# A change to a kernel

A Trainium2 kernel in Tile. Each change is traced through the code before it is run; then its result is given, and at the end why.

## The inputs

From the reference program:

~~~python
D_MODEL = 1024
BATCH = 1
SEQ = 1024
DEPTH = 1
GRID_W = 64
CTX_LEN = 256
DA_HEADS = 4
DA_HEAD_DIM = 64
DA_V_DIM = 2 * DA_HEAD_DIM
DA_WIDTH = DA_HEADS * DA_V_DIM
HG_HEADS = 4
HG_HEAD_DIM = 128
HG_WIDTH = HG_HEADS * HG_HEAD_DIM
MIX_WIDTH = DA_WIDTH + HG_WIDTH
IN_WIDTH = 3 * DA_WIDTH + 5 * HG_WIDTH
SPLITS = (DA_WIDTH, 2 * DA_WIDTH, 3 * DA_WIDTH, 3 * DA_WIDTH + HG_WIDTH,
          3 * DA_WIDTH + 2 * HG_WIDTH, 3 * DA_WIDTH + 3 * HG_WIDTH, 3 * DA_WIDTH + 4 * HG_WIDTH)
CTX_KV_END = 3 * DA_WIDTH + 3 * HG_WIDTH
CTX_SPLITS = (DA_WIDTH, 2 * DA_WIDTH, 2 * DA_WIDTH + HG_WIDTH, 2 * DA_WIDTH + 2 * HG_WIDTH)
CHUNK = 64
Q_BLOCK = 128
N_EXPERTS = 16
CAPACITY_FACTOR = 2
EXPERT_FF = 1024
ROPE_THETA = 10000.0
NORM_EPS = 1e-6
kernel_name = "hybrid_diffattn_hgrn2_ecmoe_dit_layer"
_drawn_inputs = setup_inputs
def setup_inputs(seed: int = 0) -> dict:
    key = jax.random.key(seed)
    ks = jax.random.split(key, 24)
    D = D_MODEL
    def nrm(k, shape, scale):
        return jax.random.normal(k, shape, jnp.float32) * scale
    return {
        "x": nrm(ks[0], (BATCH, SEQ, D), 1.0),
        "c": nrm(ks[1], (BATCH, D), 1.0),
        "ctx": nrm(ks[2], (BATCH, CTX_LEN, D), 1.0),
        "c_ctx": nrm(ks[3], (D,), 1.0),
        "w_ada": nrm(ks[4], (DEPTH, D, 6 * D), 0.5 * D ** -0.5),
        "b_ada": nrm(ks[5], (DEPTH, 6 * D), 0.02),
        "norm_pre_mix": 1.0 + nrm(ks[6], (DEPTH, D), 0.05),
        "norm_post_mix": 1.0 + nrm(ks[7], (DEPTH, D), 0.05),
        "norm_pre_ffn": 1.0 + nrm(ks[8], (DEPTH, D), 0.05),
        "norm_post_ffn": 1.0 + nrm(ks[9], (DEPTH, D), 0.05),
        "w_in": nrm(ks[10], (DEPTH, D, IN_WIDTH), D ** -0.5),
        "da_lambda_q1": nrm(ks[11], (DEPTH, DA_HEAD_DIM), 0.1),
        "da_lambda_k1": nrm(ks[12], (DEPTH, DA_HEAD_DIM), 0.1),
        "da_lambda_q2": nrm(ks[13], (DEPTH, DA_HEAD_DIM), 0.1),
        "da_lambda_k2": nrm(ks[14], (DEPTH, DA_HEAD_DIM), 0.1),
        "da_subln": 1.0 + nrm(ks[15], (DEPTH, DA_V_DIM), 0.05),
        "hg_lower_bound": nrm(ks[16], (DEPTH + 1, 2, HG_WIDTH), 0.5),
        "hg_norm": 1.0 + nrm(ks[17], (DEPTH, HG_HEAD_DIM), 0.05),
        "w_out": nrm(ks[18], (DEPTH, MIX_WIDTH, D), MIX_WIDTH ** -0.5),
        "w_router": nrm(ks[19], (DEPTH, D, N_EXPERTS), D ** -0.5),
        "w_gate": nrm(ks[20], (DEPTH, N_EXPERTS, D, EXPERT_FF), D ** -0.5),
        "w_up": nrm(ks[21], (DEPTH, N_EXPERTS, D, EXPERT_FF), D ** -0.5),
        "w_down": nrm(ks[22], (DEPTH, N_EXPERTS, EXPERT_FF, D), EXPERT_FF ** -0.5),
    }
def setup_inputs(seed=0):
    import zlib
    import numpy as np
    out = dict(_drawn_inputs(seed))
    spreads = {}
    factors = {'norm_post_ffn': 3.816,
     'da_lambda_k1': 2.731,
     'da_lambda_q2': 3.598,
     'da_lambda_k2': 4.412,
     'da_subln': 2.896}
    for name, (base, spread) in spreads.items():
        noise = np.random.default_rng([zlib.crc32(name.encode()), seed]).standard_normal(out[name].shape)
        drawn = base * np.exp(spread * noise) if base else spread * noise
        out[name] = jnp.asarray(drawn.astype(out[name].dtype))
    for name, factor in factors.items():
        out[name] = (out[name] * factor).astype(out[name].dtype)
    return out
~~~

## The kernel

This version passes the check below. Parts that the changes do not touch are left out, as marked.

~~~python
import math
from contextlib import ExitStack
import numpy as np
import concourse.bass as bass
from concourse import mybir
from concourse._compat import with_exitstack
F32 = mybir.dt.float32
F32R = mybir.dt.float32r
BF = mybir.dt.bfloat16
I32 = mybir.dt.int32
U16 = mybir.dt.uint16
U8 = mybir.dt.uint8
AF = mybir.ActivationFunctionType
OP = mybir.AluOpType
# ... lines 15 to 17 left out
D = 1024
T = 1024
TC = 256
TA = T + TC
# ... lines 22 to 27 left out
def shape_constants():
# ... lines 29 to 36 left out
    t = np.arange(T)
# ... lines 38 to 41 left out
    c["k_cos"] = np.ascontiguousarray(np.tile(np.cos(ang).T, (2, 1)))
    c["k_sin"] = np.ascontiguousarray(np.tile((np.sin(ang) * sign).T, (2, 1)))
# ... lines 44 to 49 left out
    return c
def weave(main, back):
    n, m = len(main), len(back)
    j = 0
    for i, f in enumerate(main):
        f()
        while j < m and (j + 1) * n <= (i + 1) * m:
            back[j]()
            j += 1
    while j < m:
        back[j]()
        j += 1
@with_exitstack
def layer(ctx: ExitStack, tc, a, out):
    nc = tc.nc
    def pool(name, side=None, **kw):
        st = ExitStack()
        p = st.enter_context(tc.tile_pool(name=name, bufs=1, reuse_waits="tile", **({"side": side} if side else {}), **kw))
        return p, st
    const, const_st = pool("const")
    ctx.enter_context(const_st)
    dram, dram_st = pool("dram", space=DRAM)
    ctx.enter_context(dram_st)
    modrow = dram.tile([4, D], F32, name="modrow")
    h2d = dram.tile([T, D], F32, name="h2d")
    x1d = dram.tile([T, D], F32, name="x1d")
    fd = dram.tile([T, D], F32, name="fd")
    cvec = const.tile([128, KT, 2], F32, name="cvec")
    nc.sync.dma_start(cvec[:, :, 0], a["c"].rearrange("o (p k) -> (o p) k", k=KT))
    nc.sync.dma_start(cvec[:, :, 1], a["c_ctx"].rearrange("(p k) -> p k", k=KT))
    ident = const.tile([128, 128], F32, name="ident")
    nc.scalar.dma_start(ident, a["k_ident"])
    masks = const.tile([128, len(LEVELS) - 1, 64], U8, name="masks")
    L = const.tile([128, 8, NE], F32, name="L")
# ... lines 84 to 89 stand in the diff
    hg_out, hg_out_st = pool("hg_out")
    outT_hg = [hg_out.tile([128, 4, 512], F32, name=f"outT_hg{b}") for b in range(2)]
    def cut(halves, ts, hs=slice(None)):
        b, t0 = divmod(ts.start, 512)
        return halves[b][:, hs, t0:t0 + ts.stop - ts.start]
    hp, hp_st = pool("hT")
    CH = {1: (512, 512), 0: (0, 512), 2: (1024, 256)}
    h_hi, h_lo = {}, {}
    def h_tiles(c):
        n = CH[c][1]
        h_hi[c] = hp.tile([128, KT, n], F32R, name=f"h_hi{c}")
        h_lo[c] = hp.tile([128, KT, n], F32R, name=f"h_lo{c}")
    h_tiles(1)
    h_tiles(0)
    wp, wp_st = pool("wring")
    pps, pps_st = pool("pps", space=PSUM)
    win = a["w_in"].rearrange("o (k p) n -> (o p) k n", p=128)
    C_Q, C_K, C_V, C_FF, C_FB, C_I, C_HQ, C_HG = [512 * i for i in range(8)]
    class Job:
        def __init__(self, c0, w, chunks, evac):
            self.c0, self.w, self.chunks, self.evac = c0, w, chunks, evac
            self.raw, self.hi, self.lo = [], [], []
        def load(self):
            kk = 1024 // self.w
            for g in range(KT // kk):
                r = wp.tile([128, kk, self.w], F32, name="wraw", bufs=2)
                nc.sync.dma_start(r, win[:, g * kk:(g + 1) * kk, self.c0:self.c0 + self.w])
                self.raw.append(r)
        def split(self):
            kk = 512 // self.w
            for g in range(KT // kk):
                r = self.raw[g // 2][:, (g % 2) * kk:(g % 2 + 1) * kk, :]
                hi = wp.tile([128, kk, self.w], F32R, name="whi", bufs=5)
                lo = wp.tile([128, kk, self.w], F32R, name="wlo", bufs=5)
                nc.scalar.copy(hi, r)
# ... lines 125 to 141 left out
    def unit_N(job, ppool, t, halves=False):
        pp = []
        def half(j):
            def f():
# ... lines 146 to 149 left out
                s = slice(z * 128, (z + 1) * 128)
# ... lines 151 to 162 left out
        return [a, b] if halves else both
# ... lines 164 to 189 left out
    def ev_gate(h, d):
        hd = heads[h]
        def evac(pp, t0, n):
            if not hasattr(hd, "T"):
                hd.T = tvp.tile([128, 2560], F32, name="T", bufs=2)
            if t0 < T:
# ... lines 196 to 198 left out
            nc.scalar.activation(hd.T[:, o:o + n], pp[:, :n], AF.Tanh, scale=0.5)
        return evac
    def ev_q(h):
        hd = heads[h]
        def evac(pp, t0, n):
            if t0 == 0:
                hd.q = hgp.tile([128, T], F32, name="q")
            nc.scalar.copy(hd.q[:, t0:t0 + n], pp[:, :n])
        return evac
    def ev_v(p):
        def evac(pp, t):
            for j in range(2):
# ... lines 211 to 213 left out
                nc.scalar.copy(hd.V[:, t:t + 2, :], pp.rearrange("p (t c) -> p t c", t=2)[:, :, j * 128:(j + 1) * 128])
        return evac
    def ev_g(h):
        def evac(pp, t0, n):
            th = hgp.tile([128, 512], F32, name="gth", tag="o")
            nc.scalar.activation(th, pp[:, :n], AF.Tanh, scale=0.5)
            nc.vector.scalar_tensor_tensor(th, th, 1.0, pp[:, :n], op0=OP.add, op1=OP.mult)
            o = cut(outT_hg, slice(t0, t0 + n), h)
            nc.vector.tensor_mul(o, o, th)
        return evac
    def hgrn_steps(h):
# ... lines 225 to 231 left out
        def init():
            hd.X = hgp.tile([128, 4608], F32, name="X")
            X, Tt = hd.X, hd.T
            for d, sl, o in ((0, slice(0, 1280), 0), (1, slice(1280, 2560), X0 + 1024)):
                j = d * 4 + h
                nc.scalar.activation(X[:, o:o + 1280], Tt[:, sl], AF.Identity, scale=nc1[:, j:j + 1], bias=c1[:, j:j + 1])
                nc.vector.tensor_scalar(Tt[:, sl], Tt[:, sl], c1[:, j:j + 1], c0[:, j:j + 1], op0=OP.mult, op1=OP.add)
            nc.vector.tensor_mul(X[:, X0:X0 + 1024], hd.q, Tt[:, 256:1280])
            nc.vector.tensor_mul(X[:, 1280:2304], hd.q, Tt[:, 1280:2304])
            hd.KM = hgp.tile([128, T], F32, name="KM")
# ... lines 242 to 250 left out
        def diag():
            lv = blocks(hd.KM, lambda t, z: hd.q[:, t * 128 + z * 64:t * 128 + z * 64 + 64])
            hd.C = hgp.tile([128, 8, 64], F32, name="C", tag="kn", bufs=2)
            nc.scalar.copy(hd.C, lv)
# ... lines 255 to 259 left out
        def level(li):
            hh = LEVELS[li]
            def f():
                X = hd.X
                hd.KM = hgp.tile([128, T], F32, name="KM")
                km = pairs(hd.KM, hh)
                nc.scalar.copy(km[:, :, 0, :], pairs(X[:, 256:1280], hh)[:, :, 0, :])
                nc.scalar.copy(km[:, :, 1, :], pairs(X[:, X0 + 1024:X0 + 2048], hh)[:, :, 1, :])
                upd_k(hh)
                if hh < 64:
                    lv = blocks(hd.KM, lambda t, z: qmix(hh, t, z))
                    upd_q(hh)
                    nc.vector.copy_predicated(hd.C, masks[:, li, None, :].to_broadcast([128, 8, 64]), lv)
                else:
# ... lines 274 to 278 left out
                    hd.A = hgp.tile([128, 8, 128], F32, name="A")
                    for z in range(2):
                        p, q = slice(64 * z, 64 * z + 64), slice(64 - 64 * z, 128 - 64 * z)
                        nc.scalar.copy(hd.A[p, :, p], hd.C[p])
                        nc.scalar.copy(hd.A[p, :, q], lv[p])
            return f
        def scale(x0, x1, t0, z, hh):
            v, tt = pairs(hd.X[:, x0:x1], hh), pairs(hd.T[:, t0:t0 + x1 - x0], hh)
            nc.vector.tensor_mul(v[:, :, z, :], v[:, :, z, :],
                                 tt[:, :, 1 - z, 0:1].to_broadcast([128, (x1 - x0) // (2 * hh), hh]))
# ... lines 289 to 291 left out
        def upd_q(hh):
            scale(1280, 2304, 1280, 0, hh)
            scale(X0, X0 + 1024, 256, 1, hh)
            ta = pairs(hd.T, hh)
            nc.vector.tensor_mul(ta[:, :, 0, 0:1], ta[:, :, 0, 0:1], ta[:, :, 1, 0:1])
        def upd_ctx():
            X, Tt = hd.X, hd.T
            nc.vector.tensor_scalar(X[:, 0:128], X[:, 0:128], Tt[:, 128:129], None, op0=OP.mult)
            o = X0 + 2048
            nc.vector.tensor_scalar(X[:, o + 128:o + 256], X[:, o + 128:o + 256], Tt[:, 2304:2305], None, op0=OP.mult)
# ... lines 302 to 308 left out
        def s_init2():
# ... lines 310 to 313 left out
            nc.scalar.copy(hd.S[:, 0, 0, :], lv[:, 0, :])
            nc.scalar.copy(hd.S[:, 1, 7, :], lv[:, 1, :])
        def natural(offs):
            tr = hps.tile([128, 4, 128], F32, name="tr", bufs=2)
            for i, o in enumerate(offs):
                nc.tensor.transpose(tr[:, i, :], hd.X[:, o:o + 128], ident)
            kn = hgp.tile([128, 4, 128], F32, name="kn", bufs=2)
            n = len(offs)
            nc.scalar.copy(kn[:, :n, :], tr[:, :n, :])
            return kn
        def state(d, ts):
# ... lines 325 to 328 left out
            def f2():
# ... lines 330 to 332 left out
                for i, t in enumerate(ts):
                    nt = t + 1 if d == 0 else t - 1
                    tot = OFF_T[d] + t * 128
                    nc.vector.scalar_tensor_tensor(hd.S[:, d, nt, :], hd.S[:, d, t, :], hd.T[:, tot:tot + 1],
                                                   lv[:, i, :], op0=OP.mult, op1=OP.add)
# ... lines 338 to 345 left out
        def outp(b):
            def f1():
                lv = hps.tile([128, 4, 128], F32, name="lv", bufs=3)
                for i in range(4):
                    t = 4 * b + i
                    s = slice(t * 128, (t + 1) * 128)
# ... lines 352 to 361 left out
                nc.vector.tensor_tensor(hd.o, lv, ss[:, 4:8, None].to_broadcast([128, 4, 128]), op=OP.mult)
            def f2():
                tr = hps.tile([128, 4, 128], F32, name="tr", bufs=2)
                for i in range(4):
                    nc.tensor.transpose(tr[:, i, :], hd.o[:, i, :], ident)
                nc.scalar.activation(outT_hg[b][:, h, :], tr.rearrange("p a b -> p (a b)"), AF.Copy,
# ... lines 368 to 372 left out
        for f, n in zip(steps, PAUSES):
# ... lines 374 to 387 left out
    def ev_rope(name, h):
        def evac(pp, t0, n):
            dst, rop, cos, sin = da[name][h], da["rop"], da["cos"], da["sin"]
            if t0 >= T:
                nc.scalar.copy(dst[:, t0:t0 + n], pp[:, :n])
                return
            s = slice(t0, t0 + n)
            sh = rop.tile([128, 512], F32, name="sh", bufs=2)
            nc.vector.stream_shuffle(sh, pp, SWAP)
            nc.vector.tensor_mul(dst[:, s], pp, cos[:, s])
            nc.vector.tensor_mul(sh, sh, sin[:, s])
            nc.vector.tensor_add(dst[:, s], dst[:, s], sh)
        return evac
    def ev_dav(p):
        def evac(pp, t):
            if t == 0:
                daV.append(tvp.tile([128, 10, 256], F32, name="T", bufs=2))
            nc.scalar.copy(daV[p][:, t:t + 2, :], pp.rearrange("p (t c) -> p t c", t=2))
# ... lines 406 to 427 left out
    def load_x(i):
        src, j = tiles[i]
# ... lines 430 to 437 left out
        nc.sync.dma_start(xts[i], a[src].rearrange("o (i p) d -> (o i) p d", p=128)[j])
# ... lines 439 to 444 left out
    silu = const.tile([128, KT, 2], F32, name="silu")
    nc.scalar.activation(silu, cvec, AF.Tanh, scale=0.5)
    nc.vector.scalar_tensor_tensor(silu, silu, 1.0, cvec, op0=OP.add, op1=OP.mult)
    nc.vector.tensor_scalar(silu, silu, 0.5, None, op0=OP.mult)
# ... lines 449 to 460 left out
    cols = const.tile([128, 42], F32, name="cols")
    lbt = const.tile([128, 8], F32, name="lbt")
    c0 = const.tile([128, 8], F32, name="c0")
    c1 = const.tile([128, 8], F32, name="c1")
    nc1 = const.tile([128, 8], F32, name="nc1")
    hgn = const.tile([128, 2], F32, name="hgn")
    lam2 = const.tile([128, 4], F32, name="lam2")
    neglam = const.tile([128, 1], F32, name="neglam")
    def small_vectors():
# ... lines 470 to 475 left out
        nc.vector.tensor_scalar(c0, lbt, 0.25, 0.75, op0=OP.mult, op1=OP.add)
        nc.vector.tensor_scalar(c1, lbt, -0.25, 0.25, op0=OP.mult, op1=OP.add)
        nc.vector.tensor_scalar(nc1, lbt, 0.25, -0.25, op0=OP.mult, op1=OP.add)
        nc.vector.tensor_scalar(hgn[:, 0:1], cols[:, 8:9], 0.5, None, op0=OP.mult)
        nc.vector.tensor_scalar(hgn[:, 1:2], cols[:, 9:10], 0.8, None, op0=OP.mult)
        lamp = st_p.tile([128, 64], F32, name="lamp")
        for i in range(2):
            nc.vector.scalar_tensor_tensor(lamp, lamv[:, 2 * i, :], 1.0, lamv[:, 2 * i + 1, :], op0=OP.mult, op1=OP.mult,
# ... lines 484 to 486 left out
        nc.vector.tensor_scalar(neglam, lam2[:, 2:3], -0.2, None, op0=OP.add)
    sts = {}
    def square_x(i):
        sq = st_p.tile([128, D], BF, name="sq", bufs=1)
        sts[i] = st_p.tile([128, 2], F32, name="st", bufs=4)
        nc.scalar.activation(sq, xts[i], AF.Square, accum_out=sts[i][:, 0:1])
    def scale_x(i):
        st = sts[i]
        rstd_of(st[:, 1:2], st[:, 0:1], D, 1)
        nc.vector.tensor_scalar(xts[i], xts[i], st[:, 1:2], None, op0=OP.mult)
# ... lines 497 to 514 left out
    nc.scalar.copy(mods[:, 0:256], mod_ps[:, 0:256])
# ... lines 516 to 520 left out
    shc = const.tile([128, KT, 2], F32, name="shc")
    scc = const.tile([128, KT, 2], F32, name="scc")
# ... lines 523 to 525 left out
    def both(i):
        return four(cols[:, i:i + 8, None].to_broadcast([128, 8, 2]))
    nc.vector.tensor_tensor(four(scc), mc[:, 1], both(34), op=OP.add)
    nc.vector.scalar_tensor_tensor(four(scc), four(scc), 1.0, both(0), op0=OP.add, op1=OP.mult)
    nc.vector.tensor_tensor(four(shc), mc[:, 0], both(26), op=OP.add)
# ... lines 531 to 543 left out
    def mod_pair(p):
        j = 1 if p == 4 else 0
        zs = slice(p % 2 * 256, p % 2 * 256 + 256)
        hf = [st_p.tile([128, 4, 256], F32, name="hf", bufs=2) for g in range(2)]
        for k in range(KT):
# ... lines 549 to 551 left out
            else:
                nc.vector.tensor_scalar(o, tp, scc[:, k, j:j + 1], shc[:, k, j:j + 1], op0=OP.mult, op1=OP.add)
        for g in range(2):
            ks = slice(4 * g, 4 * g + 4)
            nc.scalar.copy(h_hi[p // 2][:, ks, zs], hf[g])
# ... lines 557 to 564 left out
    u0 = unit_N(jobs[0], pps, 0, halves=True)
# ... lines 566 to 602 left out
    def small(name, n, dt=F32):
        t_ = const.tile([128, n], F32, name=name) if dt == F32 else rop.tile([128, 512], F32, name="cst", tag="row")[:, 0:n]
        nc.gpsimd.dma_start(t_, a[name])
        if dt != F32:
            u_ = const.tile([128, n], dt, name=name + "_c")
# ... lines 608 to 610 left out
    iota = small("k_iota", 128, BF)
    tri = small("k_tri", 128, BF)
    step = small("k_step", 35).rearrange("p (r j) -> p r j", r=5)
    pos = small("k_pos", 16)
    onesb = const.tile([128, 128], BF, name="onesb")
    nc.vector.memset(onesb, 1.0)
    daq = [(qkp if h else qk0).tile([128, T], F32, name=f"daq{h}") for h in range(4)]
    dak = [(qkp if h else qk0).tile([128, TA], F32, name=f"dak{h}") for h in range(4)]
    cos = rop.tile([128, T], F32, name="cos")
    sin = rop.tile([128, T], F32, name="sin")
    nc.scalar.dma_start(cos, a["k_cos"])
    nc.scalar.dma_start(sin, a["k_sin"])
    da.update(q=daq, k=dak, rop=rop, cos=cos, sin=sin)
    onesc = const.tile([128, 1], F32, name="onesc")
    nc.vector.memset(onesc, 1.0)
    acc_t = {}
    def ada_step(m, k):
        c0_ = 2048 + m * 512
        def f():
            aw = rop.tile([128, 512], F32, name="aw2", bufs=3)
            nc.sync.dma_start(aw, adaw[:, k, c0_:c0_ + 512])
            if k == 0:
                acc_t[m] = rop.tile([128, 512], F32, name="acc")
                nc.vector.tensor_scalar(acc_t[m], aw, silu[:, 0, 0:1], None, op0=OP.mult)
            else:
                nc.vector.scalar_tensor_tensor(acc_t[m], aw, silu[:, k, 0:1], acc_t[m], op0=OP.mult, op1=OP.add)
            if k == KT - 1:
                row = rop.tile([1, 512], F32, name="row")
                brow = rop.tile([1, 512], F32, name="brow")
                nc.scalar.dma_start(brow, a["b_ada"][:, c0_:c0_ + 512])
                mp = aps.tile([1, 512], F32, name="mp")
                nc.tensor.matmul(mp, onesc, acc_t[m], start=True, stop=True)
                nc.vector.tensor_add(row, mp, brow)
                hs = slice((m % 2) * 512, (m % 2) * 512 + 512)
                if m // 2 != 1:
                    nw = ("norm_post_mix", None, "norm_pre_ffn", "norm_post_ffn")[m // 2]
                    nc.scalar.dma_start(brow, a[nw][:, hs])
                    nc.vector.scalar_tensor_tensor(row, row, 1.0 if m // 2 == 2 else 0.0, brow, op0=OP.add, op1=OP.mult)
                nc.scalar.dma_start(modrow[m // 2:m // 2 + 1, hs], row)
        return f
    q0, q1, k0, k1, k2 = main[-5:]
    main[-5:] = [q0, k0, q1, k1, k2]
    weave(main[:-6], [ada_step(m, k) for m in range(8) for k in range(KT)])
    weave(main[-6:], [])
    aps_st.close()
    rop_st.close()
    pps_st.close()
    wp_st.close()
    hp_st.close()
    dout, dout_st = pool("da_out")
    outT_da = [dout.tile([128, 4, 512], F32, name=f"outT_da{b}") for b in range(2)]
    atp, atp_st = pool("att")
    atps, atps_st = pool("attps", space=PSUM)
    NK = TA // 128
    class Att:
        pass
    def stage(h):
        st = Att()
# ... lines 669 to 675 stand in the diff
        st.ss = at2["o"].tile([128, 16], F32, name="ss8", bufs=2)
    def prep_first():
# ... lines 678 to 684 stand in the diff
                nc.scalar.activation(Q2[a_, c], q[:, c], AF.Copy, scale=0.125)
                nc.vector.scalar_tensor_tensor(Q2[b_, c], q[:, c], 0.125, Q2[a_, c], op0=OP.mult, op1=OP.subtract)
            query(slice(0, 256))
            nc.scalar.copy(KH[a_, :], k)
            nc.vector.tensor_sub(KL[a_, :], k, KH[a_, :])
            nc.scalar.copy(KH[b_, :], k)
            if m:
                nc.scalar.copy(KL[b_, :], KL[a_, :])
            else:
                nc.vector.tensor_sub(KL[b_, :], k, KH[a_, :])
# ... lines 695 to 700 stand in the diff
    def prep_steps(h):
        b = {}
        QS = [slice(0, 512), slice(512, T)]
        KS = [slice(0, 640), slice(640, TA)]
        def qa(i):
            def f():
                if i == 0:
                    stage(h)
                    b["qh"] = atp.tile([128, T], F32R, name="qh", tag="ph")
                    b["ql"] = atp.tile([128, T], F32R, name="ql", tag="pl")
                nc.scalar.activation(b["qh"][:, QS[i]], daq[h][:, QS[i]], AF.Copy, scale=0.125)
            return f
        def qd(i):
            def f():
                s = QS[i]
                nc.vector.scalar_tensor_tensor(b["ql"][:, s], daq[h][:, s], 0.125, b["qh"][:, s],
# ... lines 717 to 725 stand in the diff
                if i == 0:
                    b["kh"] = atp.tile([128, TA], F32R, name="kh", tag="ph")
                    b["kl"] = atp.tile([128, TA], F32R, name="kl", tag="pl")
                nc.scalar.copy(b["kh"][:, KS[i]], dak[h][:, KS[i]])
            return f
        def kd(i):
            def f():
                s = KS[i]
                nc.vector.tensor_sub(b["kl"][:, s], dak[h][:, s], b["kh"][:, s])
                if i:
# ... lines 736 to 743 stand in the diff
    class Tile:
        def __init__(self, h, i):
            self.st, self.h, self.i, self.e, self.aT = atts[h], h, i, [], []
            self.sm = at2["p"].tile([128, 8], F32, name="sm", bufs=16)
# ... lines 748 to 776 stand in the diff
                self.o = atps.tile([128, 4, 128], F32, name="o")[:, 0, :]
            h = self.h
            for j in range(min(4, NK - 4 * g)):
                k = 4 * g + j
                nc.tensor.matmul(self.o, self.aT[g][:, j, :], daV[h // 2][:, k, (h % 2) * 128:(h % 2) * 128 + 128],
                                 start=(k == 0), stop=(k == NK - 1))
        def output(self):
            st, i = self.st, self.i
            nc.scalar.activation(st.o[:, i, :], self.o, AF.Copy, scale=self.sm[:, 4:5])
            sq = at2["p"].tile([128, 128], F32, name="asq")
            nc.scalar.activation(sq, st.o[:, i, :], AF.Square, accum_out=st.ss[:, i:i + 1])
    def finish_steps(h):
        st = atts[h]
        def f0():
            rstd_of(st.ss[:, 8:16], st.ss[:, 0:8], 128, 8)
        def f1():
            nc.vector.tensor_tensor(st.o, st.o, st.ss[:, 8:16, None].to_broadcast([128, 8, 128]), op=OP.mult)
        def fb(b):
            def f():
                tr = atps.tile([128, 4, 128], F32, name="o")
                for i in range(4):
                    nc.tensor.transpose(tr[:, i, :], st.o[:, 4 * b + i, :], ident)
                nc.scalar.activation(outT_da[b][:, h, :], tr.rearrange("p a b -> p (a b)"), AF.Copy,
                                     scale=hgn[:, 1:2])
            return f
        def none():
            pass
        return [(none, f0), (none, f1), (fb(0), none), (fb(1), none)]
    atts, at2 = {}, {}
    at2["p"], at2["st"] = pool("att2")
    prep_first()
    zero = at2["p"].tile([128, 1, 128], F32, name="zero")
    nc.vector.memset(zero, 0.0)
    LAG = 3
    tiles_ = []
    extra = []
    N_T = 32
    wou = a["w_out"].rearrange("o (k p) n -> (o p) k n", p=128)
    KO = [4, 5, 6, 7, 0, 1, 2, 3]
    wo_raw, wo_hi, wo_lo, wo1 = {}, {}, {}, {}
    def wo_load(k, raw):
        wo_raw[k] = raw
        nc.sync.dma_start(raw, wou[:, k, :])
    REST_TAGS = iter(("KH1", "KL1", "KH1", "KL1", "Q21", "Q21", "ph", "pl"))
    def wo_split(k, p, z, tags=None):
        if z == 0:
            for d, n in ((wo_hi, "wohi"), (wo_lo, "wolo")):
                t = next(tags) if tags else None
                d[k] = p.tile([128, D], F32R, name=f"{n}{k}", **(dict(tag=t, bufs=1 + (t[0] != "p")) if t else {}))
        s = slice(z * 512, (z + 1) * 512)
        return (lambda: nc.scalar.copy(wo_hi[k][:, s], wo_raw[k][:, s]),
# ... lines 828 to 831 left out
    def early_weights():
        qkp_st.close()
        p, wo1["st"] = pool("wo1", side="right")
        def raw(n):
            return atp.tile([128, TA], F32, name="woe", tag=n)[:, 0:D]
# ... lines 837 to 850 left out
        def sp(i):
            def fa():
                if i == 0:
                    oy["h"] = atp.tile([128, 2, 4, 128], F32R, name="oye", tag="KH0", bufs=2)
                    oy["l"] = atp.tile([128, 2, 4, 128], F32R, name="oye", tag="KL0", bufs=2)
                nc.scalar.copy(oy["h"][:, i], cut(outT_hg, slice(i * 128, (i + 1) * 128)))
            def fd_():
                nc.vector.tensor_sub(oy["l"][:, i], cut(outT_hg, slice(i * 128, (i + 1) * 128)), oy["h"][:, i])
            return fa, fd_
        return r[:2] + [sp(0), sp(1)] + r[2:]
    def mm_y(y, oh, ol, k, n):
        ns = slice(n * 512, (n + 1) * 512)
# ... lines 863 to 865 left out
    def early_y(i, k, n):
        def f():
            if i not in ytiles:
                ytiles[i] = atps.tile([128, TA], F32, name=f"s{i}")
            h, l = (oy["h"], oy["l"]) if k > 3 else (oy["dh"], oy["dl"])
            mm_y(ytiles[i], h[:, i, k % 4, :], l[:, i, k % 4, :], k, n)
        return f
    def early_ks(k):
        return [early_y(i, k, n) for i in range(2) for n in range(2)]
    fillers = sum([early_ks(k) for k in KE], [])
    def split_da(hs):
        def fa():
            if "dh" not in oy:
                for z in ("dh", "dl"):
                    oy[z] = atp.tile([128, 2, 4, 128], F32R, name="oyd", tag="Q20", bufs=2)
            for i in range(2):
                nc.scalar.copy(oy["dh"][:, i, hs], cut(outT_da, slice(i * 128, (i + 1) * 128), hs))
        def fd_():
            for i in range(2):
                nc.vector.tensor_sub(oy["dl"][:, i, hs], cut(outT_da, slice(i * 128, (i + 1) * 128), hs), oy["dh"][:, i, hs])
        return fa, fd_
    def rest_weights():
        r = []
        for k in REST:
            r += [wo_split(k, atp, z, REST_TAGS) for z in range(2)]
        def later(i, k):
            fa, fd_ = r[i]
            r[i] = (fa, lambda: (fd_(), fillers.extend(early_ks(k))))
        r.append(split_da(slice(0, 3)))
        for k in REST[:3]:
            later(-1, k)
        return r
    def fill(n):
        for f in fillers[:n]:
            f()
        del fillers[:n]
    wr = atp.tile([128, KT, NE], F32, name="wr")
    wra = atp.tile([128, KT, 32], F32, name="wra")
    nc.vector.memset(wra, 0.0)
    fold = atp.tile([128, NE], F32, name="fold")
    nc.vector.tensor_reduce(fold, ident.rearrange("p (g e) -> p e g", g=4)[:, 0:NE, :], axis=AX.X, op=OP.add)
    rrow = atp.tile([1, NE], F32, name="rrow")
    onesr = atp.tile([1, 128], F32, name="onesr")
    nc.vector.memset(onesr, 1.0)
    mrow, mcol, rbias = (atp.tile(z, F32, name=n) for n, z in (("mrow", [16, 128]), ("mcol", [128, 16]), ("rbias", [128, NE])))
    def router_steps():
        nc.sync.dma_start(wr, a["w_router"].rearrange("o (k p) e -> (o p) k e", p=128))
        nc.sync.dma_start(mrow, modrow[1:3, :].rearrange("m (k p) -> (m k) p", p=128))
        def columns():
            mc_ps = atps.tile([128, 16], F32, name="mc_ps", tag="atr")
            nc.tensor.transpose(mc_ps, mrow, ident[:16, :16])
            nc.scalar.copy(mcol, mc_ps)
        def row():
            r_ps = atps.tile([1, NE], F32, name="r_ps", tag="o")
            for k in range(KT):
                nc.tensor.matmul(r_ps, mcol[:, k:k + 1], wr[:, k, :], start=(k == 0), stop=(k == KT - 1))
            nc.scalar.copy(rrow, r_ps)
        def bias():
            rb_ps = atps.tile([128, NE], F32, name="rb_ps", tag="o")
            nc.tensor.matmul(rb_ps, onesr, rrow, start=True, stop=True)
            nc.scalar.copy(rbias, rb_ps)
        def scaled():
            nc.vector.tensor_tensor(wra[:, :, 0:NE], wr, mcol[:, 8:16, None].to_broadcast([128, KT, NE]), op=OP.mult)
        def none():
            pass
        return [(columns, scaled), (row, none), (bias, none)]
    with tc.manual_schedule(engines={nc.tensor.engine, nc.vector.engine, nc.scalar.engine}):
        for j in range(N_T + LAG + 1):
            v = tiles_[j - LAG] if 0 <= j - LAG < N_T else None
            w = tiles_[j - LAG - 1] if 0 <= j - LAG - 1 < N_T else None
            if j < N_T:
                h, i = divmod(j, 8)
                tiles_.append(Tile(h, i))
                if i == 0 and h < 3:
                    extra += prep_steps(h + 1)
                if j % 8 in (4, 5, 6, 7) and j < 16:
                    z = j % 8 - 4 + j // 8 * 4
                    nc.sync.dma_start(fd[z * 128:(z + 1) * 128, :].rearrange("p (a b) -> p a b", b=128),
                                      zero.to_broadcast([128, 8, 128]))
                if j == 22:
                    extra += early_weights()
                if j == 26:
                    for k, n in zip(REST, ("KH0", "KL0", "Q20", "Q20")):
                        wo_load(k, atp.tile([128, D], F32, name="woraw", tag=n, bufs=2))
            if j == N_T:
                extra += rest_weights() + router_steps()
            if v:
                v.trans(0)
            if j >= N_T:
                fill(1)
            if w:
                w.output()
                if w.i == 7:
                    extra += finish_steps(w.h)
            if j < N_T:
                tiles_[j].score(0)
            if v:
# ... lines 963 to 997 left out
        for f in fs[4:] + split_da(slice(3, 4)):
# ... lines 999 to 1002 left out
    at2["ost"].close()
    at2["st"].close()
    wo, wo_st = pool("wo")
    bc = {}
    for n, m in (("gp", 0), ("sh2", 1), ("a2", 2)):
        bc[n] = wo.tile([128, D], F32, name=n)
# ... lines 1009 to 1016 left out
    def ring():
# ... lines 1018 to 1022 left out
        if n % 2 == 0:
            if n < 4:
                z = n // 2
                if z not in places:
                    places[z] = tvp.tile([128, 2560], F32, name="T", bufs=2)
# ... lines 1028 to 1051 left out
    def prep(i):
        xt = atp.tile([128, D], F32, name="xt2", tag="KH0", bufs=2)
        nc.sync.dma_start(xt, xs[i])
        ts = slice(i * 128, (i + 1) * 128)
        oh = ol = None
        if i not in ytiles:
            oh = wo.tile([128, 8, 128], F32R, name="oh", bufs=2)
            ol = wo.tile([128, 8, 128], F32R, name="ol", bufs=2)
            for b, src in ((4, outT_hg), (0, outT_da)):
                nc.scalar.copy(oh[:, b:b + 4, :], cut(src, ts))
                nc.vector.tensor_sub(ol[:, b:b + 4, :], cut(src, ts), oh[:, b:b + 4, :])
        preps[i] = xt, oh, ol
    def y_half(i, b, n=4):
        xt, oh, ol = preps[i]
        if i not in ytiles:
            ytiles[i] = atps.tile([128, TA], F32, name=f"s{i % 2}")
        for k in range(b, b + n):
            for n in range(2):
                mm_y(ytiles[i], oh[:, k, :], ol[:, k, :], k, n)
    def y_close(i):
        ts = slice(i * 128, (i + 1) * 128)
        xt, y = preps[i][0], ytiles[i]
        st = wo.tile([128, 4], F32, name="st2", bufs=4)
        h2 = wo.tile([128, D], F32, name="h2", bufs=3)
        x1 = atp.tile([128, D], F32, name="x1", tag="Q20" if i % 3 > 1 else "KL0", bufs=2)
        nc.scalar.activation(h2, y[:, 0:D], AF.Square, accum_out=st[:, 0:1])
        nc.vector.tensor_mul(x1, y[:, 0:D], bc["gp"])
        rstd_of(st[:, 1:2], st[:, 0:1], D, 1)
        yield
        for n in range(2):
            ns = slice(n * 512, (n + 1) * 512)
            nc.vector.scalar_tensor_tensor(x1[:, ns], x1[:, ns], st[:, 1:2], xt[:, ns], op0=OP.mult, op1=OP.add)
        nc.sync.dma_start(x1d[ts, :], x1)
        nc.sync.dma_start(out.rearrange("o (i p) d -> (o i) p d", p=128)[i], x1)
        stats[i] = x1, h2, st
        yield
    def route_a(i, last=False):
        x1, h2, st = stats[i]
        hT = atp.tile([128, 8, 128], F32, name="h2T", tag="KH0", bufs=2) if last else wo.tile([128, 8, 128], F32, name="h2T")
        for g in range(2):
            tp = atps.tile([128, 4, 128], F32, name="htp", tag=(("s0", "atr") if last else ("atr", "o"))[g])
            for k in range(4):
                nc.tensor.transpose(tp[:, k, :], x1[:, (4 * g + k) * 128:(4 * g + k + 1) * 128], ident)
            nc.scalar.copy(hT[:, 4 * g:4 * g + 4, :], tp)
        stats[i] += (hT,)
        yield
        nc.scalar.activation(h2, x1, AF.Square, accum_out=st[:, 2:3])
        rstd_of(st[:, 3:4], st[:, 2:3], D, 1)
        yield
    def route_b(i, tag="o"):
        x1, h2, st, hT = stats[i]
        lgs = atps.tile([128, 128 + NE], F32, name="lg", tag=tag)
        for k in range(KT):
            g = k % 4
            nc.tensor.matmul(lgs[32 * g:32 * g + 32, 0:128], wra[:, k, :], hT[:, k, :], start=(k < 4), stop=(k >= 4))
        part = wo.tile([128, 128], F32, name="part")
        nc.scalar.copy(part, lgs[:, 0:128])
        yield
        lg = lgs[:, 128:128 + NE]
        nc.tensor.matmul(lg, part, fold, start=True, stop=True)
        Li = L[:, i, :]
        mx = wo.tile([128, 3], F32, name="mx", bufs=2)
        nc.vector.scalar_tensor_tensor(Li, lg, st[:, 3:4], rbias, op0=OP.mult, op1=OP.add)
        nc.vector.tensor_reduce(mx[:, 0:1], Li, axis=AX.X, op=OP.max, negate=True)
        nc.scalar.activation(Li, Li, AF.Exp, bias=mx[:, 0:1], accum_out=mx[:, 1:2])
        nc.vector.reciprocal(mx[:, 2:3], mx[:, 1:2])
        nc.vector.tensor_scalar(Li, Li, mx[:, 2:3], None, op0=OP.mult)
        bits = wo.tile([128, NE], I32, name="bits", bufs=2)
        nc.vector.tensor_scalar(bits, Li.bitcast(I32), 15, None, op0=OP.logical_shift_right)
        nc.vector.tensor_copy(high[:, i, :], bits)
        yield
    def run(steps):
        for _ in steps:
            pass
    def route_c(i, n=None, queue=nc.sync):
        x1, h2, st, hT = stats[i]
        ts = slice(i * 128, (i + 1) * 128)
        c = slice(n * 512, (n + 1) * 512) if n is not None else slice(0, D)
        nc.vector.scalar_tensor_tensor(h2[:, c], x1[:, c], st[:, 3:4], bc["a2"][:, c], op0=OP.mult, op1=OP.mult)
# ... lines 1131 to 1187 left out
    def split_piece(u):
        r = raws[u]
        hi, lo = (mo.tile(list(r.shape), F32R, name=n, bufs=LEAD + 1) for n in ("mhi", "mlo"))
        nc.scalar.copy(hi, r)
# ... lines 1192 to 1195 left out
    aux = rw.tile([128, 8, NE, 5], BF, name="aux")
    t32 = places[1][:, 2048:2176].rearrange("p (i e) -> p i e", i=8)
    def spare():
# ... lines 1199 to 1202 left out
        nc.vector.tensor_scalar(low, bits, 1.0, None, op0=OP.add)
# ... lines 1204 to 1213 left out
        nc.vector.tensor_copy(aux[:, :, :, 3:5], pos.rearrange("p (i c) -> p i c", c=2)[:, :, None, :].to_broadcast([128, 8, NE, 2]))
# ... lines 1215 to 1218 left out
    reach = places[0][:, 2048:2496].bitcast(BF).rearrange("p (j i e) -> p j i e", j=7, i=8)
# ... lines 1220 to 1222 left out
    for r in range(10):
# ... lines 1224 to 1233 left out
        if r == 5:
            key = low
            diff = t32
            nc.vector.tensor_tensor(diff, high, best[cur][:, 0:1, :].to_broadcast([128, 8, NE]), op=OP.subtract)
            nc.vector.scalar_tensor_tensor(diff, diff, 32768.0, low, op0=OP.mult, op1=OP.add)
# ... lines 1239 to 1243 left out
        nc.vector.tensor_tensor(cand, step[:, r % 5, :, None].to_broadcast([128, 7, NE]),
                                b0[:, 0:1, :].to_broadcast([128, 7, NE]), op=OP.add)
        tot = atps.tile([128, 7, NE], F32, name="tot", tag="o")
        for i0, i1 in ((0, 4), (4, 8)):
            w = [128, 7, i1 - i0, NE]
            nc.vector.tensor_tensor(reach[:, :, i0:i1, :], key[:, None, i0:i1, :].to_broadcast(w),
                                    cand[:, :, None, :].to_broadcast(w), op=OP.is_ge)
# ... lines 1251 to 1253 left out
        nc.vector.scalar_tensor_tensor(b0[:, 1:8, :], tot, CAP - 0.5, cand, op0=OP.is_ge, op1=OP.mult)
        nc.vector.tensor_reduce(b1[:, 0, :], b0.rearrange("p j e -> p e j"), axis=AX.X, op=OP.max)
    gn = places[1][:, 2176:2304].bitcast(BF).rearrange("p (z i e) -> p z i e", z=2, i=8)
    bb = best[cur][:, 0:1, :].to_broadcast([128, 8, NE])
# ... lines 1258 to 1260 left out
    for z in range(2):
        nc.tensor.matmul(sl_ps[:, z], tri, gn[:, z], start=True, stop=False)
        for i in range(7):
            nc.tensor.matmul(sl_ps[:, z, i + 1:8, :], onesb, gn[:, z, i, None, :].to_broadcast([128, 7 - i, NE]),
                             start=False, stop=(z == 0 and i == 6))
    for i in range(8):
        nc.tensor.matmul(sl_ps[:, 1], onesb, gn[:, 0, i, None, :].to_broadcast([128, 8, NE]),
                         start=False, stop=(i == 7))
    slot = rw.tile([128, 2, 8, NE], F32, name="slot")
    nc.vector.tensor_tensor(slot, sl_ps, gn, op=OP.mult)
# ... lines 1271 to 1273 left out
    def pick(e):
        x = ex[e]
        ix = mops.tile([128, 8], F32, name="ix")
        for i in range(8):
            oh = mo.tile([128, 128], BF, name="onehot", bufs=3)
# ... lines 1279 to 1281 left out
    def gather(e):
# ... lines 1283 to 1287 left out
        nc.vector.scalar_tensor_tensor(x.idx, ax[:, 3:4], 128.0, ax[:, 4:5], op0=OP.mult, op1=OP.add)
# ... lines 1289 to 1295 left out
    def split_T(src, hi, lo):
        tr = mops.tile([128, 4, 128], F32, name="tr", tag="tr")
        for j in range(4):
            nc.tensor.transpose(tr[:, j, :], src[:, j * 128:(j + 1) * 128], ident)
        nc.scalar.copy(hi, tr)
        nc.vector.tensor_sub(lo, tr, hi)
# ... lines 1302 to 1306 left out
    def gate_up(e, hf, between=None):
# ... lines 1308 to 1322 left out
        nc.vector.scalar_tensor_tensor(hid, hid, 1.0, g, op0=OP.add, op1=OP.mult)
        nc.vector.scalar_tensor_tensor(hid, hid, 0.5, u, op0=OP.mult, op1=OP.mult)
# ... lines 1325 to 1333 left out
    def bulk():
# ... lines 1335 to 1345 left out
        for t_, src in ((x.f, fd), (x.x1, x1d)):
            nc.gpsimd.indirect_dma_start(out=t_, out_offset=None, in_=src[:, :],
                                         in_offset=bass.IndirectOffsetOnAxis(ap=x.idx[:, 0:1], axis=0))
        def square(i):
            st = mo.tile([128, 4], F32, name="fst", bufs=4)
            sts.append(st)
            for z in range(2):
                sq = mo.tile([128, D], BF, name="fsq", tag="xhi")
                nc.scalar.activation(sq, fts[2 * i + z], AF.Square, accum_out=st[:, z:z + 1])
        def root(i):
            rstd_of(sts[i][:, 2:4], sts[i][:, 0:2], D, 2)
        def close(i):
            for z in range(2):
                ft = fts[2 * i + z]
                nc.vector.scalar_tensor_tensor(ft, ft, sts[i][:, 2 + z:3 + z], g2, op0=OP.mult, op1=OP.mult)
                nc.gpsimd.dma_start(out2[(2 * i + z) * 128:(2 * i + z + 1) * 128, :], ft, accum_op=OP.add)
# ... lines 1362 to 1370 left out
    def fixup(e, y, o, scale):
        x = ex[e]
        st = mo.tile([128, 4], F32, name="xst", bufs=2)
        g2 = g2t[0]
        sq = mo.tile([128, D], BF, name="fsq", tag="xhi")
        for n in range(2):
            ns = slice(n * 512, (n + 1) * 512)
            nc.vector.scalar_tensor_tensor(x.f[:, ns], y[:, ns], scale, x.f[:, ns], op0=OP.mult, op1=OP.add)
            nc.scalar.activation(sq[:, ns], x.f[:, ns], AF.Square, accum_out=st[:, n:n + 1])
# ... lines 1380 to 1382 left out
        nc.vector.scalar_tensor_tensor(o, o, st[:, 3:4], x.x1, op0=OP.mult, op1=OP.add)
# ... lines 1384 to 1386 left out
    def down(e, between):
        x = ex[e]
        y = mops.tile([128, D], F32, name="my")
        for k in range(8):
# ... lines 1391 to 1393 left out
            for n in range(2):
                ns = slice(n * 512, (n + 1) * 512)
# ... lines 1396 to 1404 left out
        nc.gpsimd.indirect_dma_start(out=fd[:, :], out_offset=bass.IndirectOffsetOnAxis(ap=x.idx[:, 0:1], axis=0),
                                     in_=ys, in_offset=None, compute_op=OP.add)
# ... lines 1407 to 1453 left out
def kernel(**inputs):
# ... lines 1455 to 1463 left out
    out = nc.dram_tensor("out_0_dram", (1, T, D), F32, kind="ExternalOutput").ap()
# ... lines 1465 to 1468 left out
~~~

## The check

Each version is built for the chip and then run in the instruction-level simulator with its race detector on. The run must end, and the outputs must be finite and agree with the reference within bounds. A version can fail by a data race, a semaphore race, a deadlock, NaN or inf, wrong values, a read of memory that it has not written, or a refusal by the build. The simulator fills memory that was never written with NaN and refuses most reads of bytes that still belong to an earlier tile. Tile gives a tile its slot at its first write; tiles of one tag take their slots in the order in which the code first writes them, while other ready work may be reordered; a deadlock over slots is found when the kernel is built. The race detector takes semaphore waits and drains, with what follows from them, as order. Queue order serves between TensorE's matmuls and transposes, except in the row-tile case below; on another engine it does not order a compute instruction's write after an earlier compute instruction's read, whatever the distance. It also counts as data races, when nothing orders them, two engines on one PSUM bank and 32-partition quadrant, reads included; two matmuls from different row tiles of one tiling mode into one bank and quadrant; and two Pool instructions in which different Q7 cores both read or both write the same 16 partitions, the cores being counted from each operand's start partition. A wait on an engine's compute instruction covers its earlier compute instructions. Most reads of SBUF or PSUM bytes last written under another tensor's name are refused, padding included.

## Change 1, to the kernel above

~~~diff
--- before.py
+++ after.py
@@ -84,6 +84,8 @@
     high = const.tile([128, 8, NE], U16, name="high")
     half_neg = const.tile([128, 16], F32, name="half_neg")
     nc.vector.memset(half_neg, -0.5)
+    neg1 = const.tile([128, 2], F32, name="neg1")
+    nc.vector.memset(neg1, -1.0)
     def rstd_of(dst, ss, n, w):
         nc.vector.tensor_scalar(dst, ss, 1.0 / n, EPS, op0=OP.mult, op1=OP.add)
         nc.gpsimd.tensor_tensor(dst, dst, half_neg[:, :w], op=OP.pow)
@@ -669,7 +671,12 @@
         atts[h] = st
         st.Q2 = [atp.tile([128, T], F32R, name=f"Q2{h % 2}", bufs=2) for m in range(2)]
         st.KH, st.KL = ([atp.tile([128, TA], F32R, name=f"{n}{h % 2}", bufs=2) for m in range(2)] for n in ("KH", "KL"))
+        st.QS = atp.tile([128, T], F32R, name=f"QS{h % 2}")
         return st
+    def raw_copy(dst, src):
+        nc.sync.dma_start(dst.bitcast(F32), src.bitcast(F32))
+    def halves(m):
+        return slice(64 * m, 64 * m + 64), slice(64 - 64 * m, 128 - 64 * m)
     def sums(h):
         st = atts[h]
         st.o = at2["o"].tile([128, 8, 128], F32, name="o8", bufs=2)
@@ -678,7 +685,7 @@
         st = stage(0)
         rest = []
         for m in range(2):
-            a_, b_ = slice(64 * m, 64 * m + 64), slice(64 - 64 * m, 128 - 64 * m)
+            a_, b_ = halves(m)
             q, k = daq[0][a_, :], dak[0][a_, :]
             Q2, KH, KL = st.Q2[m], st.KH[m], st.KL[m]
             def query(c, Q2=Q2, q=q, a_=a_, b_=b_):
@@ -695,6 +702,9 @@
             rest.append(lambda query=query: query(slice(256, T)))
         for f in rest:
             f()
+        for m in range(2):
+            a_, b_ = halves(m)
+            raw_copy(st.QS[b_, :], st.Q2[m][a_, :])
         qk0_st.close()
         at2["o"], at2["ost"] = pool("att_o")
         sums(0)
@@ -717,9 +727,10 @@
                                                op0=OP.mult, op1=OP.subtract)
                 if i:
                     for m in range(2):
-                        p = slice(64 * m, 64 * m + 64)
-                        nc.gpsimd.dma_start(atts[h].Q2[m][0:64, :], b["qh"][p, :])
-                        nc.gpsimd.dma_start(atts[h].Q2[m][64:128, :], b["ql"][p, :])
+                        p, o = halves(m)
+                        raw_copy(atts[h].Q2[m][p, :], b["qh"][p, :])
+                        raw_copy(atts[h].Q2[m][o, :], b["ql"][p, :])
+                        raw_copy(atts[h].QS[o, :], b["qh"][p, :])
             return f
         def ka(i):
             def f():
@@ -736,8 +747,8 @@
                     for m in range(2):
                         p = slice(64 * m, 64 * m + 64)
                         for z in range(2):
-                            nc.gpsimd.dma_start(atts[h].KH[m][64 * z:64 * z + 64, :], b["kh"][p, :])
-                            nc.gpsimd.dma_start(atts[h].KL[m][64 * z:64 * z + 64, :], b["kl"][p, :])
+                            raw_copy(atts[h].KH[m][64 * z:64 * z + 64, :], b["kh"][p, :])
+                            raw_copy(atts[h].KL[m][64 * z:64 * z + 64, :], b["kl"][p, :])
                     sums(h)
             return f
         return [(qa(0), qd(0)), (qa(1), qd(1)), (ka(0), kd(0)), (ka(1), kd(1))]
@@ -748,29 +759,33 @@
         def score(self, m):
             st, i = self.st, self.i
             s = self.s = atps.tile([128, TA], F32, name=f"s{m}")
+            t = slice(i * 128, (i + 1) * 128)
+            a_, b_ = halves(m)
+            whole = self.h == 0 and i < 2
+            parts = (slice(0, 128),) * 3 if whole else (a_, b_, a_)
             for c0, n in ((0, 512), (512, 512), (1024, 256)):
-                nc.tensor.matmul(s[:, c0:c0 + n], st.Q2[m][:, i * 128:(i + 1) * 128], st.KH[m][:, c0:c0 + n],
-                                 start=True, stop=False)
-                nc.tensor.matmul(s[:, c0:c0 + n], st.Q2[m][:, i * 128:(i + 1) * 128], st.KL[m][:, c0:c0 + n],
-                                 start=False, stop=True)
+                nc.tensor.matmul(s[:, c0:c0 + n], st.Q2[m][:, t], st.KH[m][:, c0:c0 + n], start=True, stop=False)
+            for p, (c0, n) in zip(parts, ((0, 512), (512, 512), (1024, 256))):
+                q = st.QS if p == b_ else st.Q2[m]
+                nc.tensor.matmul(s[:, c0:c0 + n], q[p, t], st.KL[m][p, c0:c0 + n], start=False, stop=True)
         def expo(self, m):
             s = self.s
             nc.vector.tensor_reduce(self.sm[:, m:m + 1], s, axis=AX.X, op=OP.max, negate=True)
-            ee = at2["p"].tile([128, TA], F32, name=f"e{m}", bufs=4 - m)
+            ee = at2["p"].tile([128, TA], F32, name=f"e{m}", bufs=4 - 2 * m)
             nc.scalar.activation(ee, s, AF.Exp, bias=self.sm[:, m:m + 1], accum_out=self.sm[:, 2 + m:3 + m])
             self.e.append(ee)
         def combine(self):
             sm, e = self.sm, self.e
-            nc.vector.reciprocal(sm[:, 4:6], sm[:, 2:4])
-            nc.vector.tensor_scalar(sm[:, 6:7], sm[:, 2:3], sm[:, 5:6], neglam, op0=OP.mult, op1=OP.mult)
-            nc.vector.scalar_tensor_tensor(e[0], e[1], sm[:, 6:7], e[0], op0=OP.mult, op1=OP.add)
+            nc.gpsimd.tensor_tensor(sm[:, 4:6], sm[:, 2:4], neg1, op=OP.pow)
+            nc.gpsimd.tensor_scalar(sm[:, 6:7], sm[:, 2:3], sm[:, 5:6], neglam, op0=OP.mult, op1=OP.mult)
+            nc.gpsimd.scalar_tensor_tensor(e[0], e[1], sm[:, 6:7], e[0], op0=OP.mult, op1=OP.add)
         def trans(self, g):
             n = min(4, NK - 4 * g)
             tr = atps.tile([128, 4, 128], F32, name="atr")
             for j in range(n):
                 nc.tensor.transpose(tr[:, j, :], self.e[0][:, (4 * g + j) * 128:(4 * g + j + 1) * 128], ident)
             aT = at2["p"].tile([128, 4, 128], F32, name="aT", bufs=3)
-            nc.scalar.copy(aT[:, :n, :], tr[:, :n, :])
+            (nc.vector.tensor_copy if g == 1 else nc.scalar.copy)(aT[:, :n, :], tr[:, :n, :])
             self.aT.append(aT)
         def value(self, g):
             if g == 0:
~~~

### Trace

1. The hunks in order.
   - Const: `neg1` [128,2] F32, set to -1 by VectorE.
   - `stage`: new tile `QS{h%2}`, [128,1024] F32R, one slot per tag. New helpers `raw_copy` (SP DMA, both sides bitcast to F32) and `halves`.
   - `prep_first`: two copies `st.Q2[m][a_]` to `st.QS[b_]`.
   - `qd(1)`: Q2 is laid out by `halves(m)`, copies move from the Pool queue to SP, and a QS copy is added. `kd(1)`: the KH and KL copies move to SP.
   - `score`: three full-row matmuls, then three against KL, on 64 rows except for `whole` tiles.
   - `expo`: `e1` slots go from 3 to 2.
   - `combine`: three instructions move from VectorE to GpSimd.
   - `trans`: the g == 1 evacuation moves from ScalarE to VectorE.

2. `neg1`. Who writes it before `combine` reads it? `nc.vector.memset(neg1, -1.0)` writes both columns under that name, before any tile is scored. The Pool read is a cross-engine dependency that Tile fences. Closed.

3. Are the QS bytes right? For m=0, `halves` gives a_=0:64 and b_=64:128, so QS[64:128] takes Q2[0][0:64], the high part of map 0's query. For m=1, a_=64:128 and b_=0:64, so QS[0:64] takes Q2[1][64:128]. All 128 rows are written, over all 1024 columns. For head 0 the copies stand after `for f in rest: f()`, so columns 256 to 1024 of Q2 are already written. In `qd(1)`, `p, o = halves(m)` and QS[o] receives `qh[p]`, the same layout. Both column halves of `qh` come from qa(0) and qa(1), traced earlier.

4. Does the Q2 swap keep the product? Before, Q2[m] held qh in rows 0:64 and ql in 64:128. Now, for m=1, qh is in 64:128 and ql in 0:64. KH[m] and KL[m] hold the same 64 rows in both halves (`for z in range(2)`), so the KH sum is unchanged. For head 0, `query` already put the high part in a_ and the remainder in b_. Consistent.

5. Score arithmetic, m=0, i=3, h=0: parts are (0:64, 64:128, 0:64).
   - Columns 0:512: Q2[0][0:64] (qh) against KL[0][0:64].
   - Columns 512:1024: `p == b_`, so QS[64:128] (qh) against KL[0][64:128].
   - Columns 1024:1280: Q2[0][0:64] again.

   For m=1, QS[0:64] serves the middle piece. Slices compare by value, so the selection works; for `whole`, slice(0,128) equals neither half and Q2 is used. What is lost is ql·kl, a product of two rounding remainders, each small beside its operand. The result stays close to the former one. Stationary and moving operands share start partition 0 or 64, which the row tile requires.

6. Row tiles and banks. Do two different row tiles write one bank? `s` is 1280 fp32 = 5120 bytes, padded to three banks, so the pieces fall in banks 0, 1 and 2 of the tile. For s0 the 64-row writes are rows 0:64, 64:128 and 0:64 by bank; for s1 they are 64:128, 0:64 and 64:128. Each bank meets one 64-row tile within a tile and across later tiles, since the tags s0 and s1 are fixed per m. The full-row matmul in the same bank is of another tiling mode and shares rows with the partial one. The count is s0 3 + s1 3 + atr 1 + o 1 = 8 banks. The Trainium skill's tensor engine page states that matmuls start and complete in program order, so a reader waiting for the last matmul also has the middle one. Closed.

7. Accumulation. The three `start=True` matmuls now all precede the `start=False` ones. Does one group's start clear another's bits? Per the skill's PSUM page, a `first_mm` clears only its own 2 KiB bank in the written quadrants. Each piece has its own bank, and the stop=False to stop=True pair is intact.

8. `raw_copy` legality. The skill's DMA page says a float32r source is read as float32 and a float32r destination always casts, which only the Pool queue may do. Both sides are bitcast to F32, so this is a plain copy, legal on SP. The bits move unchanged, and the tensor name is unchanged. Does a builder rule require a float32r matmul operand to be produced as float32r? The Trainium skill does not say; the bytes were rounded when `qh`, `ql`, `kh` and `kl` were written as F32R. This stays a residual risk.

9. QS slot reuse. QS0 for head 2 is first written in prep_steps(2), added at j=8. Its last reader is head 0's tile i=7, scored in j=7. The TensorE order is manual and puts those reads earlier, so the SP copy's wait can be met. Head 3 with QS1 behaves the same from j=16. `ph` and `pl` are single slots: kh waits for the SP copies of qh, which wait only for finished heads. No cycle.

10. `e1` with two slots. Tile j's expo(1) needs the combine of tile j-2. That combine depends on expo of j-2 alone, which is earlier on every engine. The call order lies in left-out lines 963 to 997; `trans(0)` at j needs combine of j-3, which is consistent. Nothing printed closes a cycle.

11. `combine` on GpSimd. Operands are `sm`, `neg1`, `neglam`, `e[0]` and `e[1]`, all SBUF, so the PSUM ban is not met. `pow` by `tensor_tensor` on this engine already occurs in `rstd_of`. Sums of exponentials are positive, so pow -1 is finite. All operands start at partition 0, so each Q7 core meets only its own 16 partitions, and Tile fences the sm and e chains. In-place output on e[0] has the same pattern as its input. The transposes then wait on Pool instead of VectorE, a dependency Tile derives.

12. `trans`, g=1: `nc.vector.tensor_copy` reads the `atr` bank after the transposes and writes F32 into `aT`, with n=4. One PSUM input, legal. The other g values stay on ScalarE; the tag's next tile waits on release.

13. Space: QS adds 2 × 4096 bytes and e1 gives back 5120, about 3 KiB net. The total cannot be formed.

14. Weighing. No ordering, layout or bank fault was found. The riskiest new access is the middle KL matmul on rows b_ from QS, closed by `raw_copy(atts[h].QS[o, :], b["qh"][p, :])` and the fixed bank-to-row-tile map. The residue is a build refusal, over the float32r bitcast or space. The forecast is a pass.

Verdict before the run: it passes the check (chance of passing: 69 in 100).

### Result

The version was refused by the build.

~~~text
ValueError: I-5296: Engine Pool is invalid for TensorScalarPtr instruction. Must be DVE. A scalar_tensor_tensor runs only on the Vector engine (DVE), and the compiler refuses the program. Use nc.vector.scalar_tensor_tensor
  line 1481, in kernel: layer(tc, aps, out)
  line 1001, in layer: tiles_[j - 1].combine()
  line 781, in combine: nc.gpsimd.scalar_tensor_tensor(e[0], e[1], sm[:, 6:7], e[0], op0=OP.mult, op1=OP.add)
~~~

## Trying a fix

The message refuses line 781, the last of `combine`: `nc.gpsimd.scalar_tensor_tensor` builds a TensorScalarPtr instruction, in its scalar_tensor_tensor form, which only DVE runs. Change 1 moved all three instructions of `combine` from VectorE to GpSimd, and the last has no Pool form. Line 1001 is its caller. The two calls before it in `combine`, `tensor_tensor` with `pow` and `tensor_scalar` with two column scalars, went through. A repair must compute `e[0] + e[1] * sm[:, 6:7]` from instructions that Pool accepts. `e[1]` has no other printed use after `combine`, so it can be scaled in place and then added to `e[0]`. Returning the line to VectorE would also do, but would give up that part of the move. No other printed line calls `scalar_tensor_tensor` on GpSimd.

~~~diff
--- before.py
+++ after.py
@@ -779,5 +779,6 @@
             nc.gpsimd.tensor_tensor(sm[:, 4:6], sm[:, 2:4], neg1, op=OP.pow)
             nc.gpsimd.tensor_scalar(sm[:, 6:7], sm[:, 2:3], sm[:, 5:6], neglam, op0=OP.mult, op1=OP.mult)
-            nc.gpsimd.scalar_tensor_tensor(e[0], e[1], sm[:, 6:7], e[0], op0=OP.mult, op1=OP.add)
+            nc.gpsimd.tensor_scalar(e[1], e[1], sm[:, 6:7], None, op0=OP.mult)
+            nc.gpsimd.tensor_tensor(e[0], e[0], e[1], op=OP.add)
         def trans(self, g):
             n = min(4, NK - 4 * g)
~~~

Both replacements use instruction kinds that `combine` already passed on Pool. Product and sum stay the same in F32, all operands are in SBUF and start at partition 0, and Tile fences the added chain through `e[1]`; no tile or byte is added. The refusal came at the first combined tile, so the 64-row matmuls of later tiles, the F32 bitcasts before F32R operands and the space total could still hide a fault. A pass is likelier than not. Chance of passing: 77 in 100.

The patched version was refused by the build.

~~~text
ValueError: Not enough space for pool "wo1" with 32 kb per partition, max_allocated=0 in MemoryType.SB. There was 30.09375 kb per partition left
  Pool allocated at kernel.py:67
  line 1482, in kernel: layer(tc, aps, out)
~~~

### A second try, on top of the first

The run shows the first fault gone: the build passed `combine`, and a fault that it hid now shows. Pool `wo1` asks for 32 kb per partition and 30.09375 are left, 1952 bytes too few. Change 1 added `QS0` and `QS1`, 2 × 4096 bytes, and `neg1`, 32 padded; the dropped `e1` slot returned 5120. So 3104 net are lost, where 1152 were spare. A second `e1` slot returns 5120. `combine` now runs on Pool alone and needs only its own tile's exponentials, so the next `e1` write can wait for it. `QS` in `atp` also outlives the scores: pool `wo` had 52992 bytes before the change, now 44768, and its printed tiles alone take 45888. `at2["p"]` is open before `prep_first()` and closed before `wo`, so `QS` belongs there.

~~~diff
--- before.py
+++ after.py
@@ -672,5 +672,5 @@
         st.Q2 = [atp.tile([128, T], F32R, name=f"Q2{h % 2}", bufs=2) for m in range(2)]
         st.KH, st.KL = ([atp.tile([128, TA], F32R, name=f"{n}{h % 2}", bufs=2) for m in range(2)] for n in ("KH", "KL"))
-        st.QS = atp.tile([128, T], F32R, name=f"QS{h % 2}")
+        st.QS = at2["p"].tile([128, T], F32R, name=f"QS{h % 2}")
         return st
     def raw_copy(dst, src):
@@ -772,5 +772,5 @@
             s = self.s
             nc.vector.tensor_reduce(self.sm[:, m:m + 1], s, axis=AX.X, op=OP.max, negate=True)
-            ee = at2["p"].tile([128, TA], F32, name=f"e{m}", bufs=4 - 2 * m)
+            ee = at2["p"].tile([128, TA], F32, name=f"e{m}", bufs=4 - 3 * m)
             nc.scalar.activation(ee, s, AF.Exp, bias=self.sm[:, m:m + 1], accum_out=self.sm[:, 2 + m:3 + m])
             self.e.append(ee)
~~~

During attention the total falls 2016 bytes below the original, so `wo1` should have about 35.09 kb, and `wo` only the 32 bytes of `neg1` less than originally. The new risk is the single `e1` slot: each write waits for the previous tile's `combine`. Pool is outside the manual schedule and that `combine` needs only earlier work, so no cycle shows, though the call order rests on left-out lines. The 64-row matmuls are traced by now. Chance of passing: 77 in 100.

The patched version passed the check.

The pass confirms the Pool forms in `combine` and a fitting `wo1`; it was not run on a chip. The patch cures both refusals, giving up `e1` double buffering. Freeing that slot covers 1952 by itself; moving `QS` was not tested alone. "pool `wo` had 52992 bytes before the change, now 44768" is inferred, with left-out tiles and pool placement guessed, so the shortage in `wo` is not shown.

## Why change 1 failed

Two rules of the build decide. By the message, the fused `scalar_tensor_tensor` belongs to the Vector engine alone; before the change `combine` called it on `nc.vector`. By the second message, a pool must fit in what the open pools leave of the partition: before the change no `QS` tile stood beside `wo1`, and its space was enough.

On a chip. The build refuses this version, so no program exists and nothing reaches a chip.

The trace in hindsight. Step 11 went wrong. It took the three moved lines together, checked memory, value range and start partitions, and found a precedent only for `tensor_tensor` with `pow`, in `rstd_of`. No line of the step asks whether Pool has `scalar_tensor_tensor`.

The printed code gave a warning: in the kernel before the change every printed `scalar_tensor_tensor` is called on `nc.vector`, while the printed compute call on `nc.gpsimd` is the `pow` alone. That pattern is no proof, but it left this line without the precedent that its neighbour had.

Step 13 counted the tiles' growth rightly, 8192 less 5120 bytes, but left out the small `neg1`. It was right that the total cannot be formed from the printed lines, and the second fault lay in that total.

Step 14 forecast a pass, which was wrong. It named a build refusal over the float32r bitcast or space as the residue, and so left out a refusal over the engine of an instruction. Space did refuse the first patched version, once the first refusal was gone. The bitcast did not: the patched version keeps `raw_copy` and passes, which settles the residual risk of step 8 for these copies.

To carry over. When a change moves instructions from `nc.vector` to `nc.gpsimd`, check each instruction form by itself for whether Pool has it; legal operands, or a precedent for another form such as `tensor_tensor`, do not settle it for `scalar_tensor_tensor`, which the build allows only on the Vector engine. When a change adds net bytes and the total cannot be formed, count that as a real risk of refusal.
